# A change to a kernel

A Trainium2 kernel in Tile. Each change is traced through the code before it is run; then its result is given, and at the end why.

## The inputs

From the reference program:

~~~python
D_MODEL = 1024
BATCH = 1
SEQ = 256
DEPTH = 1
M_HEADS = 4
M_HEAD_DIM = D_MODEL // (2 * M_HEADS)
M_CHUNK = 64
CONV_W = 4
A_HEADS = 8
A_KV_GROUPS = 2
A_HPG = A_HEADS // A_KV_GROUPS
A_HEAD_DIM = D_MODEL // (2 * A_HEADS)
CMP_BLOCK = 32
CMP_STRIDE = 16
SEL_BLOCK = 64
SEL_TOP_N = 16
WINDOW = 512
Q_BLOCK = 128
FORCED_BONUS = 1e3
NUM_BUCKETS = 32
MAX_DISTANCE = 128
N_EXPERTS = 32
TOP_K = 4
D_EXPERT = D_MODEL
SWIGLU_LIMIT = 7.0
SWIGLU_ALPHA = 1.702
EXPERT_ROWS = 128
EPS = 1e-6
D_MIX = M_HEADS * M_HEAD_DIM + A_HEADS * A_HEAD_DIM
SPLIT_SIZES = (
    M_HEADS * M_HEAD_DIM,
    M_HEADS * M_HEAD_DIM,
    M_HEADS * M_HEAD_DIM,
    M_HEADS * M_HEAD_DIM,
    M_HEADS,
    M_HEADS,
    A_HEADS * A_HEAD_DIM,
    A_KV_GROUPS * A_HEAD_DIM,
    A_KV_GROUPS * A_HEAD_DIM,
    A_KV_GROUPS * A_HEAD_DIM,
    A_KV_GROUPS * A_HEAD_DIM,
    A_KV_GROUPS * A_HEAD_DIM,
    A_KV_GROUPS * A_HEAD_DIM,
    A_HEADS * 3,
)
D_IN = sum(SPLIT_SIZES)
IDX_DIM = 64
def setup_inputs(seed=0):
    out = dict(first_inputs(seed))
    for name, value in second_inputs(seed + 1).items():
        if name != "x":
            out[name + "_2"] = value
    return out
def setup_inputs(seed=0):
    import zlib
    import numpy as np
    out = dict(_drawn_inputs(seed))
    spreads = {}
    factors = {'g_post_ffn': 4.075,
     'pos_cmp_k': 200.0,
     'b_router': 4.311,
     'b_up': 8.0,
     'b_down': 8.0,
     'ada_b_2': 8.0,
     'q_norm_g_2': 8.0,
     'k_norm_g_2': 8.0,
     'idx_k_ln_g_2': 83.279,
     'idx_k_ln_b_2': 200.0,
     'conv_b_2': 8.0,
     'd_skip_2': 5.772,
     'ssm_norm_g_2': 3.676,
     'a_log_2': 29.384}
    for name, (base, spread) in spreads.items():
        noise = np.random.default_rng([zlib.crc32(name.encode()), seed]).standard_normal(out[name].shape)
        drawn = base * np.exp(spread * noise) if base else spread * noise
        out[name] = jnp.asarray(drawn.astype(out[name].dtype))
    for name, factor in factors.items():
        out[name] = (out[name] * factor).astype(out[name].dtype)
    return out
~~~

## The kernel

This version passes the check below. Parts that the changes do not touch are left out, as marked.

~~~python
import numpy as np
from collections import deque
from contextlib import ExitStack
import concourse.bass as bass
import concourse.tile as tile
from concourse import mybir
F32 = mybir.dt.float32
F32R = mybir.dt.float32r
BF = mybir.dt.bfloat16
I32 = mybir.dt.int32
U32 = mybir.dt.uint32
AF = mybir.ActivationFunctionType
OP = mybir.AluOpType
AX = mybir.AxisListType
PSUM = bass.MemoryType.PSUM
# ... lines 16 to 18 left out
S, D = 256, 1024
# ... lines 20 to 126 left out
NE = 32
class Stream:
    def __init__(self, nc, loads):
        self.nc, self.loads = nc, loads
        self.free, self.tiles, self.next, self.until = deque(), {}, 0, {}
    def add(self, pool, tags, until=None):
# ... lines 133 to 135 left out
    def pump(self):
        while self.free and self.next < len(self.loads):
# ... lines 138 to 140 left out
            a, b, src = self.loads[self.next]
# ... lines 142 to 151 left out
class Flow:
# ... lines 153 to 156 left out
        self.pe, self.engines, self.bias = pe, engines, 0.0
# ... lines 158 to 187 left out
    def halves(self, parts, after=None):
# ... lines 189 to 227 left out
        while any(p is not None for p in self.pend):
# ... lines 229 to 231 left out
    def early(self, blocks, n, bias=0.0, between=None):
# ... lines 233 to 243 left out
        self.bias, b = bias, self.bias
        for w in got:
            w[1]()
        self.bias = b
# ... lines 248 to 250 left out
    def group(self, name, n, products, then, blocks, before=None):
# ... lines 252 to 256 left out
        for j, (parts, after) in enumerate(blocks):
# ... lines 258 to 261 left out
        def run():
            give = lambda: self.done.add(("g", name))
# ... lines 264 to 271 left out
def build(tc, A, out):
    nc = tc.nc
    ACT, SP = nc.scalar, nc.sync
    PE = Load(nc.tensor, PE_PRICES)
    V, G = (Load(e, p, lambda: PE.t) for e, p in ((nc.vector, DVE_PRICES), (nc.gpsimd, POOL_PRICES)))
    top = ExitStack()
    top.enter_context(tc.manual_schedule())
    con = top.enter_context(tc.tile_pool(name="con", bufs=1))
# ... lines 280 to 286 left out
    loads, at = [], {}
    def plan(name, ls):
        at[name] = range(len(loads), len(loads) + len(ls))
# ... lines 290 to 306 left out
        at[n] = []
# ... lines 308 to 424 left out
        V.tensor_scalar(sc, th, 0.5, None, op0=OP.mult)
# ... lines 426 to 441 left out
    def mod_out(t2, out, bias, nq):
        out, bias = (x.rearrange("p (q i) -> p i q", i=4) for x in (out, bias))
# ... lines 444 to 446 left out
    def row_of(out, col, tiles, back=None):
# ... lines 448 to 460 left out
    def norm_rows(xn, x, ss, pool, third=0):
# ... lines 462 to 566 left out
        V.tensor_tensor(ang, ang, nr, op=OP.add)
        V.tensor_scalar(cosin[:, :, 1], ang, PI, -PI, op0=OP.min, op1=OP.max)
        ACT.activation(cosin, cosin, AF.Sin)
    def block2(ss=None):
        bk = ExitStack()
        sb = bk.enter_context(tc.tile_pool(name="b2", bufs=1))
# ... lines 573 to 579 left out
        V.t = G.t = PE.t = 0.0
# ... lines 581 to 584 left out
        if ss is None:
            ss = T("ss4", [128, 2])
# ... lines 587 to 616 left out
        def idx_lane():
# ... lines 618 to 633 left out
            sq = T("kisq", [128, 2, 64])
# ... lines 635 to 711 left out
        def head_norm(t, h0, n, g):
            s2 = T("hn", [128, 2, n], bufs=2, tag=f"hn{n}")
            jk = [T("hjk", [128, 512], bufs=2) for _ in range(2)]
# ... lines 715 to 759 left out
        def att_heads():
            P, M, X = {}, {}, {}
# ... lines 762 to 824 left out
        def cb_lane():
            for q in range(4):
                p = PB("pcb")
                PE.matmul(p[:, 0:256], bcT[:, q, 0:128], bcT[:, 4 + q], start=True, stop=True)
                PE.matmul(p[:, 256:384], bcT[:, q, 128:256], bcT[:, 4 + q, 128:256], start=True, stop=True,
                          skip_group_check=True)
# ... lines 831 to 841 left out
        def xc_lane(g):
            for i in range(2):
# ... lines 844 to 847 left out
                V.tensor_tensor(xc[:, i, 512 * g:512 * g + 512].rearrange("p (h d) -> p h d", h=8),
                                p.rearrange("p (h d) -> p h d", h=8),
                                dt[:, i, 8 * g:8 * g + 8, None].to_broadcast([128, 8, 64]), op=OP.mult)
        def ssm_v(c):
            v = T("sv", [128, 2, 2, 2, 128], F32R, bufs=2)
            for i in range(2):
                G.tensor_tensor(v[:, i], ui[:, None, None, :].to_broadcast([128, 2, 2, 128]),
                                ahl[:, i, :, 2 * c:2 * c + 2, None].to_broadcast([128, 2, 2, 128]), op=OP.mult)
            return v
        def ssm_lane():
# ... lines 858 to 860 left out
            for c in range(16 + 2):
                if c < 16:
# ... lines 863 to 866 left out
                    for j in range(2):
                        PE.matmul(t1[:, 256:512], slr, ahl[:, 0, j, 2 * c:2 * c + 2, None].to_broadcast([128, 2, 128]),
                                  start=j == 0, stop=False, skip_group_check=True)
                        PE.matmul(t1[:, 256:512], onr, vc[:, 1, j].rearrange("p h l -> p (h l)"), start=False, stop=j == 1,
                                  skip_group_check=True)
# ... lines 872 to 879 left out
                if 0 < c < 17:
                    e = E.pop(c - 1)
                    t = Y[c - 1] = PB("pys")
                    for k in range(2):
                        h = 2 * (c - 1) + k
                        o = t[64 * k:64 * k + 64]
                        PE.matmul(o[:, 0:256], xc[:, 0, 64 * h:64 * h + 64], e[:, 0:2, k], start=True, stop=False,
                                  skip_group_check=True)
                        PE.matmul(o[:, 128:256], xc[:, 1, 64 * h:64 * h + 64], e[:, 2, k], start=False, stop=True,
                                  skip_group_check=True)
                yield
                if c < 16:
                    e = E[c]
                    V.tensor_tensor(e, e, cbm[:, c // 4, :, None, :].to_broadcast([128, 3, 2, 128]), op=OP.mult)
# ... lines 894 to 904 left out
        def za_lane(g):
            def f(t, free):
# ... lines 907 to 909 left out
                for c in range(2):
                    ACT.activation(th[c], t[c], AF.Tanh, scale=0.5)
# ... lines 912 to 919 left out
        def ga_lane(g):
            def f(t, free):
# ... lines 922 to 927 left out
                for c in range(2):
                    ACT.activation(v[c], t[c], AF.Tanh, scale=0.5)
# ... lines 930 to 947 left out
        def zs_lane(g):
            def f(t, free):
# ... lines 950 to 954 left out
                for c in range(2):
                    ACT.activation(th[c], t[c], AF.Tanh, scale=0.5)
# ... lines 957 to 962 left out
        def zs_mul(g, th):
# ... lines 964 to 968 left out
            for c in range(2):
                ACT.activation(th[c], v[c], AF.Square)
# ... lines 971 to 973 left out
            for a in range(2):
                for i in range(2):
                    PE.matmul(tq[:, i:i + 1], th[0][:, 256 * a + 128 * i:256 * a + 128 * i + 128], ones[:, 0:1],
                              start=a == 0 and i == 0, stop=a == 1, skip_group_check=True)
# ... lines 978 to 981 left out
            rsqrt(r, q, sb, G)
            yield 2
            lane("c", zs_norm(g, r))
        def zs_norm(g, r):
            tb = PA("prb")
            for i in range(2):
                PE.transpose(tb[:, 128 * i:128 * i + 128], r[:, i:i + 1].to_broadcast([128, 128]), ident)
# ... lines 989 to 996 left out
        def branch(name, src, n, ready, after=None):
            i0, m = at[name][0], len(at[name])
            t, yks = [], []
            def mm(k, m_, w):
# ... lines 1001 to 1005 left out
                for c in range(4):
                    cc = 4 * m_ + c
                    for n_, (wi, hi) in enumerate(PASS):
                        PE.matmul(t[cc // 2][:, 256 * (cc % 2):256 * (cc % 2) + 256], w[wi][:, 128 * c:128 * c + 128],
                                  yk[hi], start=k == 0 and n_ == 0 and cc % 2 == 0, stop=k == n - 1 and n_ == 2,
                                  skip_group_check=True)
                if after and k == n - 1 and m_ == 1:
                    after(t)
            for k in range(n):
                raw = ws.get(i0 + k // 2)
                ready(k)
                yk = cols(src[:, k], sb)
# ... lines 1018 to 1028 left out
        gg = T("gg3", [128, D], tag="cbm")
# ... lines 1030 to 1036 left out
        def merge(k):
# ... lines 1038 to 1040 left out
            ACT.copy(yk[0][:, k], u)
        def mm(k, m_, w):
            if k == 0:
                to.append([(PB if m_ else PA)("pout") for i in range(2)])
            for i in range(2):
                for n_, (wi, hi) in enumerate(PASS):
                    PE.matmul(to[m_][i], yk[hi][:, k, 128 * i:128 * i + 128], w[wi], start=k == 0 and n_ == 0,
                              stop=k == 7 and n_ == 2)
            if k == 7:
                sl = slice(512 * m_, 512 * m_ + 512)
                for i in range(2):
                    y = T("hjk", [128, 512], bufs=2)
                    V.tensor_tensor(y, to[m_][i], gg[:, sl], op=OP.mult)
                    (V if m_ and i else G).tensor_tensor(xt[:, i, sl], xt[:, i, sl], y, op=OP.add)
                    SP.dma_start(ov_[:, i, sl], xt[:, i, sl])
# ... lines 1056 to 1068 left out
    ar = big.enter_context(tc.tile_pool(name="ar", bufs=1))
    AR = lambda j, name, shape, dt=F32: ar.tile(shape, dt, name=name, tag=f"s{j}")
    LAST = at["idx"][0]
    give = lambda *js: ws.add(ar, [f"s{j}" for j in js], LAST)
# ... lines 1073 to 1076 left out
    sb = b1.enter_context(tc.tile_pool(name="b1", bufs=1))
# ... lines 1078 to 1085 left out
    TL = lambda name, shape, dt=F32, bufs=1, tag=None: sb.tile(shape, dt, name=name, tag=tag or name, bufs=bufs)
    T = lambda name, shape, dt=F32, bufs=1, tag=None: se.tile(shape, dt, name=name, tag=tag or name, bufs=bufs)
    ws.add(wA, WA)
    give(10)
# ... lines 1090 to 1097 left out
    silu_c(sb)
    wc = AR(5, "wc", [128, 2, 16, 64])
    kz = AR(7, "pcT", [128, 8, 256])
    pcT = kz
    G.memset(pcT, 0.0)
    xn = AR(2, "xn", [128, 2, D])
    ss = T("ss", [128, 2])
    for i in range(2):
        ACT.activation(xn[:, i], xt[:, i], AF.Square, accum_out=ss[:, i:i + 1])
    norm_rows(xn, xt, ss, sb)
# ... lines 1108 to 1111 left out
    def bu_lane():
        bu, bh = AR(8, "bu", [128, 1024]), AR(9, "bh", [128, 3, 512], BF)
# ... lines 1114 to 1117 left out
        for j in range(3):
# ... lines 1119 to 1123 left out
            if j < 2:
                ACT.copy(bu[:, 512:1024], bh[:, j])
# ... lines 1126 to 1130 left out
        V.tensor_reduce(sel, ident.rearrange("p (g e) -> p e g", g=4), axis=AX.X, op=OP.add)
    t = PY("pmod")
    xT = AR(9, "xTn", [128, 8, 256])
# ... lines 1134 to 1138 left out
    ACT.copy(w8[:, :256], tb[:8, :256])
    d8 = dr.tile([8, 384], F32, name="d8")
    ACT.dma_start(d8, w8)
    for j in range(8):
        mod_part(t, f"ada0{j}", j, 0, 4, j == 0, j == 7)
        if 1 < j < 6:
            for k in (2 * j - 4, 2 * j - 3):
                ev(xT[:, k], xk(k))
    t2 = PB("pmodT")
    m = mod_rows(t, sb)
# ... lines 1149 to 1152 left out
    hs = [AR(3 + j, f"h{j}", [128, 8, 256], F32R) for j in range(2)]
    first = fl.early(blocks("qa", 4), 3)
    hk = h_halves(hs, lambda k: xT[:, k], a1, modc[:, 0:8], lambda: T("hf", [128, 256], bufs=2))
    bias = AR(0, "bias", [128, 8, 256])
    trev = AR(6, "trev", [128, 8, 256])
    def bias_lane():
# ... lines 1159 to 1170 left out
        for j in range(4):
# ... lines 1172 to 1174 left out
            ev(bias[:, 2 * j:2 * j + 2].rearrange("p a b -> p (a b)"), tf)
        done.add("bias")
    kz = AR(1, "kz", [128, 2, 2, 2, 256])
# ... lines 1178 to 1193 left out
    def qa_lane(t, free):
        qo["qa"] = AR(2, "qo", [128, 2, 1024])
        qaT = qo["q"] = qo["qa"][:, 0].rearrange("p (c t) -> p c t", c=4)
        for c in range(2):
            ACT.activation(qaT[:, 2 * c:2 * c + 2].rearrange("p a b -> p (a b)"), t[c], AF.Copy, scale=0.125)
        yield
    def kv_blocks():
        for j, (p, after) in enumerate(blocks("kva", 2)):
# ... lines 1202 to 1209 left out
    def kv_lane(t, free):
        for br in range(2):
            src = t[1][:, 256 * br:256 * br + 256]
            for g in range(2):
                for o in range(2):
                    (ACT.copy if o else V.tensor_copy)(kz[64 * o:64 * o + 64, br, o, g], src[64 * g:64 * g + 64])
            yield
        for i in range(2):
            ev(vtok[:, :, i], t[2 + i][:, :256].rearrange("p (b d) -> p b d", b=2))
            ACT.activation(gate[:, i], t[2 + i][:, 256:280], AF.Tanh, scale=0.5)
        lane("a", att_lane())
        yield
        V.tensor_scalar(gate, gate, 0.5, 0.5, op0=OP.mult, op1=OP.add)
        for i, n in enumerate(("pos_k", "pos_v")):
            for g in range(2):
                for b in range(2):
                    base = t[0][64 * g:64 * g + 64, 256 * i + b:256 * i + b + 1]
                    v = bass.AP(tensor=base.tensor, offset=base.offset, ap=[list(base.ap[0]), [2, 16], [16, 15]])
                    V.tensor_tensor(xcmp[i][64 * b:64 * b + 64, :, g], v,
                                    par(n)[64 * b:64 * b + 64, :, None].to_broadcast([64, 16, 15]), op=OP.add)
# ... lines 1230 to 1232 left out
    def cmp_lane():
# ... lines 1234 to 1238 left out
        for l in range(16):
            PE.matmul(t[:30, 64:128], xcmp[1][:, l].rearrange("p g i -> p (g i)"), wc[:, 1, l], start=l == 0, stop=l == 15,
                      skip_group_check=True)
# ... lines 1242 to 1247 left out
        N = (7, 15)
        tt = [t[:, 128 * i:128 * i + 120].rearrange("p (h s) -> p h s", h=8) for i in range(2)]
        for i in range(2):
            for c in range(4):
                PE.matmul(tt[i][:, 2 * c:2 * c + 2, :N[i]], qo["q"][:, c, 128 * i:128 * i + 128],
                          kcz[:, :, 15 * (c // 2):15 * (c // 2) + N[i]], start=i == 0 and c == 0, stop=True,
                          skip_group_check=True)
# ... lines 1255 to 1257 left out
        R = range(2)
        wide = lambda i, j: mx[:, i, j, :, None].to_broadcast([128, 8, N[i]])
        for i in R:
            V.tensor_tensor(s[i], tt[i][:, :, :N[i]], bias[:, :, 31 + 128 * (1 - i)::16][:, :, :N[i]], op=OP.add)
        for i in R:
            V.tensor_reduce(mx[:, i, 0], s[i], axis=AX.X, op=OP.max)
        V.tensor_scalar(mx[:, :, 0], mx[:, :, 0], -1.0e20, None, op0=OP.max)
        for i in R:
            V.tensor_tensor(s[i], s[i], wide(i, 0), op=OP.subtract)
        yield
        for i in R:
            ACT.activation(s[i], s[i], AF.Exp)
        yield
        for i in R:
            V.tensor_reduce(mx[:, i, 1], s[i], axis=AX.X, op=OP.add)
# ... lines 1273 to 1275 left out
        for i in R:
            for g in range(2):
                V.tensor_tensor(sc_[i][:, 4 * g:4 * g + 4, 15 * g:15 * g + N[i]], s[i][:, 4 * g:4 * g + 4],
                                wide(i, 2)[:, 4 * g:4 * g + 4], op=OP.mult)
        yield
        for i in R:
# ... lines 1282 to 1289 left out
    def att_lane():
        units = [(h, br) for h in range(8) for br in range(2)]
        n = len(units)
        P, M, S, W, X = {}, {}, {}, {}, {}
        ty = None
        qaT = qo["q"]
        for k in range(n + 3):
            u = k - 3
            if 0 <= u:
# ... lines 1299 to 1303 left out
                pT = X.pop(u)
                PE.matmul(o[:, 0:256], vtok[:, br, 0, 64 * g:64 * g + 64], pT[:, 0:256], start=br == 0, stop=False,
                          skip_group_check=True)
                PE.matmul(o[:, 128:256], vtok[:, br, 1, 64 * g:64 * g + 64], pT[:, 256:384], start=False, stop=False,
                          skip_group_check=True)
# ... lines 1309 to 1313 left out
            if k < n:
                h, br = units[k]
                t = S[k] = PA("psc")
                PE.matmul(t[:, 0:128], qaT[:, h // 2, 0:128], kz[:, br, h % 2, h // 4, 0:128], start=True, stop=True)
                PE.matmul(t[:, 128:384], qaT[:, h // 2, 128:256], kz[:, br, h % 2, h // 4, :], start=True, stop=True,
                          skip_group_check=True)
            if 0 <= k - 1 < n:
                m = M[k - 1]
                for i, (a, b) in enumerate(((0, 128), (128, 384))):
                    ACT.activation(P[k - 1][:, a:b], P[k - 1][:, a:b], AF.Exp, bias=m[:, i:i + 1], accum_out=m[:, 2 + i:3 + i])
            if 0 <= u and units[u][0] % 2 and units[u][1]:
# ... lines 1325 to 1327 left out
                for hh in (h - 1, h):
                    PE.matmul(ty[64 * (hh % 2):64 * (hh % 2) + 64, 0:256], vcm, pcT[:, hh], start=False, stop=True,
                              skip_group_check=True)
            yield
            if k < n:
                h, br = units[k]
                t = S.pop(k)
                m = M[k] = T("mx", [128, 6], bufs=3)
                p = P[k] = T("P", [128, 384], bufs=3)
                V.tensor_tensor_reduce(p[:, 0:128], t[:, 0:128], bias[:, h, 128:256], op0=OP.add, op1=OP.max, scale=1.0,
                                       scalar=-3.0e38, accum_out=m[:, 0:1])
                V.tensor_tensor_reduce(p[:, 128:384], t[:, 128:384], bias[:, h], op0=OP.add, op1=OP.max, scale=1.0,
                                       scalar=-3.0e38, accum_out=m[:, 1:2])
                V.tensor_scalar(m[:, 0:2], m[:, 0:2], -1.0, None, op0=OP.mult)
            if 0 <= k - 1 < n:
# ... lines 1343 to 1345 left out
                for i, (a, b) in enumerate(((0, 128), (128, 384))):
# ... lines 1347 to 1349 left out
            if 0 <= k - 2 < n:
                x = X[k - 2] = T("pT", [128, 384], bufs=2)
                ACT.copy(x, W.pop(k - 2)[:, :384])
# ... lines 1353 to 1357 left out
    def put_y(c, v):
        if yc[0] is None:
            yc[:] = [AR(8 + j, f"yc{j}", [128, 8, 256], F32R) for j in range(2)]
        n = v.shape[-1]
        o = 0
        ACT.copy(yc[0][:, c, o:o + n], v)
        V.tensor_tensor(yc[1][:, c, o:o + n], v, yc[0][:, c, o:o + n], op=OP.subtract)
        done.add(("y", c))
    qk = AR(6, "qk", [128, 8, 256])
# ... lines 1367 to 1373 left out
    def o_lane(t, free):
        qo["o"] = og = qo["qa"][:, 1].rearrange("p (i d) -> p i d", i=2)
        for i in range(2):
            ACT.activation(og[:, i], t[i], AF.Tanh, scale=0.5)
        yield
        G.tensor_scalar(og, og, 0.5, 0.5, op0=OP.mult, op1=OP.add)
# ... lines 1380 to 1383 left out
    def if_products(t, w, j):
        for k in range(8):
            for n, (wi, hi) in enumerate(PASS):
                PE.matmul(t[0][:64, :256], w[wi][:, 64 * k:64 * k + 64], hs[hi][:, k], start=k == 0 and n == 0,
                          stop=k == 7 and n == 2)
    def if_lane(t, free):
        while "pcT" not in done:
            yield
        gr = AR(5, "gr", [4, 8, 256])
        bif = par("b_if")
        ig, fx, u, z, z2, s_, cum, am = (gr[:, i] for i in range(8))
        grs["R"] = ig
# ... lines 1396 to 1400 left out
        ACT.activation(u, u, AF.Exp, scale=-1.0)
        yield
        V.tensor_scalar(z, u, 2.0, None, op0=OP.add)
        V.reciprocal(z, z)
        G.tensor_tensor(z, z, u, op=OP.mult)
        yield from log1p_from(s_, z, z2, G)
        G.tensor_scalar(fx, fx, 0.0, None, op0=OP.min)
        yield
        G.tensor_scalar(s_, s_, -2.0, None, op0=OP.mult)
        G.tensor_tensor(fx, s_, fx, op=OP.add)
# ... lines 1411 to 1415 left out
        V.tensor_tensor(am, ig, cum, op=OP.subtract)
        V.tensor_tensor_scan(ig, am, z, -3.0e38, OP.max, OP.add)
        V.tensor_tensor(cum, cum, ig, op=OP.add)
        yield
        t = PB("pam")
        for j, src in enumerate((am, cum)):
            for i in range(2):
                PE.transpose(t[:, (2 * j + i) * 4:(2 * j + i) * 4 + 4], src[:, 128 * i:128 * i + 128], ident[:4, :4])
        yield
        V.tensor_copy(acol.rearrange("p a b -> p (a b)"), t[:, 0:8])
        ACT.activation(emc.rearrange("p a b -> p (a b)"), t[:, 8:16], AF.Exp, scale=-1.0)
    fin = {}
    def mlstm_lane():
# ... lines 1429 to 1431 left out
        ig = grs["R"]
        for hp in range(2):
            tb = PB("pRb")
            for j in range(2):
                h = 2 * hp + j
                PE.matmul(tb[:, 256 * j:256 * j + 256], ident[0:4, h:h + 1].to_broadcast([4, 128]), ig, start=j == 0, stop=True,
                          skip_group_check=True)
            yield
            if hp:
                give(5)
# ... lines 1442 to 1449 left out
            ACT.activation(w, w, AF.Exp, scale=-1.0)
            for j in range(2):
# ... lines 1452 to 1454 left out
                PE.matmul(tq[:, 256:384], qk[:, 4 + h, 128:256], qk[:, h, 128:256], start=True, stop=True, skip_group_check=True)
# ... lines 1456 to 1463 left out
                PE.matmul(nm[:, 1], w[:, j, 128:256], vext[:, 0, h], start=True, stop=False, skip_group_check=True)
                PE.matmul(nm[:, 1], w[:, j, 256:384], vext[:, 1, h], start=False, stop=True, skip_group_check=True)
# ... lines 1466 to 1478 left out
        for h in range(4):
            sl = slice(128 * h, 128 * h + 128)
            (G if h % 2 else V).tensor_tensor(ym[:, :, sl], ym[:, :, sl], og[:, :, sl], op=OP.mult)
# ... lines 1482 to 1488 left out
        fin["t"] = AR(6, "fin", [128, 1536])
        yield from row_of(fin["t"][:, 0:1024], ggc, at_once(PB))
    ggc = TL("ggc", [128, 8])
    a2 = con.tile([128, 8], F32, name="a2")
    b2 = modc[:, 24:32]
# ... lines 1494 to 1497 left out
    def ada_lane(owner, js, t):
        k = MODS[js[0]][:-1]
        if js[0] in (0, 8, 12, 16):
            mrow[k] = mod_rows(t, sb)
# ... lines 1502 to 1509 left out
        out, bias, lo = {"ada1": (modc[:, 16:32], "b_ada", 16), "ada2": (modc[:, 32:40], "b_ada", 32),
                         "ada3": (modc[:, 40:48], "b_ada", 40), "mod1": (mod2c[:, 16:24], "ada_b2", 16)}[k]
        w = out.shape[1]
        mod_out(t2, out, par(bias)[:, lo:lo + w], w // 4)
        done.add(("g", k))
        if k == "ada1":
            V.tensor_tensor(ggc, modc[:, 16:24], par("g_post_mix"), op=OP.mult)
        if k == "ada2":
            V.scalar_tensor_tensor(a2, modc[:, 32:40], 1.0, par("g_pre_ffn"), op0=OP.add, op1=OP.mult)
            V.tensor_tensor(wra, wr, a2[:, :, None].to_broadcast([128, 8, 32]), op=OP.mult)
# ... lines 1520 to 1533 left out
    def along(n, before=None):
        steps = ada(n)
        def f(j):
            if j - 1 in AFTER[n]:
                next(steps)
            if before:
                before(j)
        return f, steps
    lane("a", bias_lane())
    def group(n, kind, q, f, before=None):
        b, steps = along(n, before)
        fl.group(n, 2, kind, (q, f), first if n == "qa" else blocks(n, 4), b)
        for _ in steps:
# ... lines 1547 to 1552 left out
    until(lambda: "bias" in done)
# ... lines 1554 to 1559 left out
    fl.plain(lambda: give(3, 4))
    t = []
    def wo(k, m_, first, last, w):
# ... lines 1563 to 1565 left out
        for i in range(2):
            for n, (wi, hi) in enumerate(PASS):
# ... lines 1568 to 1583 left out
    R = range(2)
    sq, ss, rs = TL("sq1", [128, 4]), TL("ss1", [128, 2]), TL("rs1", [128, 2])
    gg1 = fin["t"][:, 0:1024]
    xq = AR(2, "xq", [128, 2, D])
    for i in R:
        for m in R:
            ACT.activation(fin["t"][:, 1024:1536], t[2 * i + m], AF.Square, accum_out=sq[:, 2 * i + m:2 * i + m + 1])
            V.tensor_tensor(xq[:, i, 512 * m:512 * m + 512], t[2 * i + m], gg1[:, 512 * m:512 * m + 512], op=OP.mult)
    tl = PB("pbrow")
    acc(tl[:, 0:32], [(b2[:, k:k + 1].to_broadcast([128, 128]), wr[:, k]) for k in range(8)])
    V.tensor_reduce(ss, sq.rearrange("p (i m) -> p i m", m=2), axis=AX.X, op=OP.add)
    rstd(rs, ss)
# ... lines 1596 to 1601 left out
    for i in R:
        V.scalar_tensor_tensor(xt[:, i], xq[:, i], rs[:, i:i + 1], xt[:, i], op0=OP.mult, op1=OP.add)
        ACT.activation(xq[:, i], xt[:, i], AF.Square, accum_out=s2[:, i:i + 1])
    x2T = AR(1, "x2T", [128, 8, 256])
    for i in R:
        for k0 in (0, 4):
            tp = PA("px2T")
            for k in range(4):
                PE.transpose(tp[:, 128 * k:128 * k + 128], xt[:, i, 128 * (k0 + k):128 * (k0 + k) + 128], ident)
            (ACT.copy if k0 else V.tensor_copy)(x2T[:, k0:k0 + 4, 128 * i:128 * i + 128],
# ... lines 1612 to 1616 left out
    for k in range(8):
        o = 32 * (k % 4)
        PE.matmul(tl[o:o + 32, 0:256], wra[:, k], x2T[:, k], start=k < 4, stop=k >= 4, skip_group_check=True)
    late = AR(7, "late", [128, 1760])
    lp = late[:, 0:256]
    ACT.copy(lp, tl[:, 0:256])
    tl = PA("plog2")
    for i in R:
        PE.matmul(tl[:, 32 * i:32 * i + 32], lp[:, 128 * i:128 * i + 128], sel, start=i == 0, stop=True, skip_group_check=True)
    mod0(M0[0], M0[1])
    pos = con.tile([128, 2, 32], F32, name="pos")
# ... lines 1628 to 1635 left out
    for i in R:
        V.scalar_tensor_tensor(lg[:, i], tl[:, 32 * i:32 * i + 32], r2[:, i:i + 1], brow, op0=OP.mult, op1=OP.add)
    for i in R:
        V.max(mx[:, i], lg[:, i])
    for i in R:
        V.max_index(ix[:, i], mx[:, i], lg[:, i])
    V.tensor_copy(ixf, ix)
    wide = [128, 2, 4, 32]
    V.tensor_tensor(hit, cs("iota32")[:, None, None, :].to_broadcast(wide), ixf[:, :, 0:4, None].to_broadcast(wide), op=OP.is_equal)
    with nc.allow_low_precision(reason="ones and zeros"):
        V.tensor_reduce(member, hit.rearrange("p i j e -> p i e j"), axis=AX.X, op=OP.add)
    tp = PB("ppos")
    PE.matmul(tp[:, 0:32], us16, member[:, 0], start=True, stop=True)
    PE.matmul(tp[:, 32:64], ones16, member[:, 0], start=True, stop=False, skip_group_check=True)
    PE.matmul(tp[:, 32:64], us16, member[:, 1], start=False, stop=True, skip_group_check=True)
    tc_ = PA("pcnt")
    acc(tc_[:1, 0:32], [(ones16[:, 0:1], member[:, i]) for i in R])
    xn = xq
    xh = [AR(8 + i, f"xh{i}", [128, 2, D], F32R) for i in R]
    for i in R:
        ACT.activation(xh[0][:, i], xt[:, i], AF.Copy, scale=r2[:, i:i + 1])
        V.tensor_scalar(xn[:, i], xt[:, i], r2[:, i:i + 1], None, op0=OP.mult)
    V.scalar_tensor_tensor(pos, tp[:, 0:64].rearrange("p (i e) -> p i e", i=2), 1.0, member, op0=OP.add, op1=OP.mult)
    V.tensor_scalar(pos, pos, -1.0, None, op0=OP.add)
    V.tensor_copy(counts, tc_[:1, 0:32])
    V.tensor_reduce(cmf, tc_[:1, 0:32], axis=AX.X, op=OP.max)
    V.tensor_copy(cmax, cmf)
    for e, c in ((V, slice(0, 512)), (G, slice(512, 1024))):
        e.tensor_tensor(xh[1][:, :, c], xn[:, :, c], xh[0][:, :, c], op=OP.subtract)
    mod0(M0[1], 8)
    bd, gT = late[:32, 0:D], late[:32, D:D + 256]
    ACT.dma_start(bd, A["b_down"])
    mrow = mod_rows(tm, sb)
    t2 = PB("pmodT")
    mod_T(mrow, t2)
    mod_out(t2, mod2c[:, 0:16], par("ada_b2")[:, 0:16], 4)
    b1.close()
    mo = ExitStack()
    sb = mo.enter_context(tc.tile_pool(name="mo", bufs=1))
    pa = mo.enter_context(tc.tile_pool(name="pa", bufs=1, space=PSUM))
    ps = mo.enter_context(tc.tile_pool(name="pm", bufs=2, space=PSUM))
    PU = lambda name: ps.tile([128, 512], F32, name=name, tag="u", bufs=1)
    PM = lambda name: ps.tile([128, 512], F32, name=name, tag="m")
    PO = lambda name: ps.tile([128, 512], F32, name=name, tag="o", bufs=1)
    yacc = [[pa.tile([128, 512], F32, name=f"yacc{i}{n}") for n in range(2)] for i in range(2)]
# ... lines 1681 to 1705 stand in the diff
        V.tensor_scalar(sm[:, :, 0:1], mx[:, :, 0:1], -1.0, None, op0=OP.mult)
        for i in range(2):
            ACT.activation(pr[:, i], mx[:, i, 0:4], AF.Exp, bias=sm[:, i, 0:1], accum_out=sm[:, i, 1:2])
        V.reciprocal(sm[:, :, 1:2], sm[:, :, 1:2])
        V.tensor_tensor(pr, pr, sm[:, :, 1:2].to_broadcast([128, 2, 4]), op=OP.mult)
        V.tensor_tensor(hit, hit, pr[:, :, :, None].to_broadcast(wide), op=OP.mult)
        V.tensor_reduce(gates, hit.rearrange("p i j e -> p i e j"), axis=AX.X, op=OP.add)
        V.tensor_scalar(ghalf, gates, 0.5, None, op0=OP.mult)
        yield
        tg = PM("pgT")
        for i in range(2):
            PE.transpose(tg[:32, 128 * i:128 * i + 128], gates[:, i], ident)
        ACT.copy(gT, tg[:32, :256])
        yield
        for i in range(2):
            for n in range(2):
                PE.matmul(yacc[i][n], gT[:, 128 * i:128 * i + 128], bd[:, 512 * n:512 * n + 512], start=True, stop=False,
                          skip_group_check=True)
        yield
    def up_bias(e, U):
        for q in range(4):
            PE.matmul(U[32 * q:32 * q + 32], e96[:, e:e + 1].to_broadcast([96, 32]),
                      bu3.rearrange("p (b c) -> p b c", b=2)[:, :, 256 * q:256 * q + 256], start=True, stop=False,
                      skip_group_check=True)
    def up_k(U, x, k, wt):
        for q in range(4):
            PE.matmul(U[32 * q:32 * q + 32], x, wt.rearrange("p a (b c) -> p (a b) c", b=2)[:, :, 256 * q:256 * q + 256],
                      start=False, stop=k == 7, skip_group_check=True)
    def swiglu(U, act, lc, th):
        V.tensor_scalar(act, U[:, 0:256], 7.0, None, op0=OP.min)
        V.tensor_scalar(lc, U[:, 256:512], -7.0, 7.0, op0=OP.max, op1=OP.min)
        ACT.activation(th, act, AF.Tanh, scale=0.5 * 1.702)
        V.scalar_tensor_tensor(act, th, 1.0, act, op0=OP.add, op1=OP.mult)
        V.scalar_tensor_tensor(act, lc, 1.0, act, op0=OP.add, op1=OP.mult)
    def act_T(act, dst):
        t = PM("paT")
        for c in range(2):
            PE.transpose(t[:, 128 * c:128 * c + 128], act.rearrange("p (f c) -> p c f", c=2)[:, c], ident)
        ACT.copy(dst, t[:, :256].rearrange("p (c s) -> p c s", c=2))
    def slots(e, s0, tag, bufs=1):
        gt = sb.tile([128, 2, 128], F32, name="gt", tag="gt" + tag)
        for i in range(2):
            V.tensor_scalar(gt[:, i].rearrange("p (r w) -> p r w", r=4), iota[:, None, s0:s0 + 32].to_broadcast([128, 4, 32]),
                            pos[:, i, e:e + 1], ghalf[:, i, e:e + 1], op0=OP.is_equal, op1=OP.mult)
        yield
        t = PM("pG")
        for i in range(2):
            PE.transpose(t[:, 128 * i:128 * i + 128], gt[:, i], ident)
        g = sb.tile([128, 256], F32, name=tag, tag=tag, bufs=bufs)
        V.tensor_copy(g, t[:, :256])
        yield g
    def down(aT, wd):
        t = PM("pY")
        for k in range(8):
            h, c = divmod(k, 2)
            for q in range(4):
# ... lines 1762 to 1787 stand in the diff
        for k in range(8):
            for j, (h, i) in enumerate(((0, 0), (1, 0), (0, 1), (1, 1))):
                PE.matmul(t[:, 32 * k:32 * k + 32], xh[h][:, i, 128 * k:128 * k + 128], So[:, i],
                          start=k == 0 and j == 0, stop=j == 3, skip_group_check=True)
        for k in range(8):
            src, c = t[:, 32 * k:32 * k + 32], slice(k, k + 1)
            if k % 2:
                ACT.activation(x[:, k], src, AF.Identity, bias=b2[:, c], scale=a2[:, c])
            else:
                V.tensor_scalar(x[:, k], src, a2[:, c], b2[:, c], op0=OP.mult, op1=OP.add)
        return x
    def chunk_up(e, x, wu, act, P=PO):
        U = P("pUo")
        up_bias(e, U)
        for k in range(8):
            up_k(U, x(k), k, wu(k))
        lc, th = (sb.tile([128, 256], F32, name=n, tag=n) for n in ("lco", "tho"))
        swiglu(U, act, lc, th)
    def chunk_down(e, b, act, wd):
        gl_ = slots(e, 32 * b, "Go")
        next(gl_)
        a = sb.tile([128, 2, 128], F32, name="aTo", tag="aTo")
        act_T(act, a)
        g = next(gl_)
        y_out(down(a, wd), yz[2])
        scatter(g, yz[2])
    hints = (ET.PE,)
    def announce(what, e):
        tc.mark_branch_hint_location(f"{what}{e}", hint=rv[e] > 32, engines=hints)
# ... lines 1817 to 1823 stand in the diff
            with tc.If(rv[e] > 64):
                chunk_down(e, 2, ov[:, 2 * (e % 2) + 1], wd)
            chunk_down(e, 1, ov[:, 2 * (e % 2)], wd)
    def far(e, r, b=3):
        with tc.If(r > 32 * b):
            x = gather_chunk(e, b)
            def weights(src, k):
                t = AR(3 + k % 2, "wf", [128, 2048])
                v = t.rearrange("p (a b) -> p a b", a=src[0])
# ... lines 1833 to 1856 stand in the diff
        if e < NE:
            i0 = at[f"up{e}"][0]
# ... lines 1859 to 1865 stand in the diff
            announce("up", e)
            act, lc, th = (sb.tile([128, 256], F32, name=n, tag=n, bufs=b) for n, b in (("act", 2), ("lc", 1), ("th", 1)))
            if e:
                gs = slots(e - 1, 0, "G", 2)
# ... lines 1870 to 1880 stand in the diff
                    rv[e + 1] = counted(e + 1)
            swiglu(U, act, lc, th)
            if e > 8:
                next(tb, None)
            over_up(e, wu, xT)
            if e == NE - 1:
                announce("down", e)
            for j in range(8):
                ws.done(i0 + j)
        if e:
            d0 = at[f"down{e - 1}"][0]
            wd = [ws.get(d0 + k) for k in range(4)]
            if e == NE:
                gs = slots(e - 1, 0, "G", 2)
                next(gs)
                g = next(gs)
                over_down(e - 1, wd)
                tc.mark_branch_hint_location("far", hint="LikelyTaken", engines=hints)
            else:
                announce("down", e - 1)
            y_out(down(aT[e - 1], wd), yz[e % 2])
        if e < NE:
            aT[e] = sb.tile([128, 2, 128], F32, name="aT", tag="aT", bufs=2)
            act_T(act, aT[e])
        if e:
            scatter(g, yz[e % 2])
            if e < NE:
# ... lines 1908 to 1915 stand in the diff
            far(e, nc.values_load(counts[0:1, e:e + 1], engines=many, min_val=0, max_val=256))
    sq, ss, rs = (sb.tile([128, n], F32, name=f"{m}3") for m, n in (("sq", 4), ("ss", 2), ("rs", 2)))
    yg = AR(8, "yg", [128, 2, D])
    jk = AR(0, "jk", [128, D])
    s3 = con.tile([128, 2], F32, name="ss4")
    for n in (1, 0):
        for i in range(2):
            sl = slice(512 * n, 512 * n + 512)
            ACT.activation(jk[:, 0:512], yacc[i][n], AF.Square, accum_out=sq[:, 2 * i + n:2 * i + n + 1])
            V.tensor_tensor(yg[:, i, sl], yacc[i][n], gg2[:, sl], op=OP.mult)
    V.tensor_reduce(ss, sq.rearrange("p (i m) -> p i m", m=2), axis=AX.X, op=OP.add)
    rstd(rs, ss)
    for i in R:
        V.scalar_tensor_tensor(xt[:, i], yg[:, i], rs[:, i:i + 1], xt[:, i], op0=OP.mult, op1=OP.add)
        ACT.activation(jk, xt[:, i], AF.Square, accum_out=s3[:, i:i + 1])
    mo.close()
    bx.close()
    big.close()
    block2(s3)
    top.close()
_OUT = ((1, 256, 1024), "float32")
def kernel(**inputs):
    import concourse.bacc as bacc
    from concourse.bass_utils import run_bass_kernel_spmd as run
    nc = bacc.Bacc("TRN2", target_bir_lowering=False, num_devices=1)
    arrays, aps = {}, {}
    for name, a in prep(inputs).items():
        arrays[f"in_{name}"] = a
        aps[name] = nc.dram_tensor(f"in_{name}", a.shape, mybir.dt.from_np(a.dtype), kind="ExternalInput").ap()
    out = nc.dram_tensor("out_0", _OUT[0][1:], mybir.dt.from_np(np.dtype(_OUT[1])), kind="ExternalOutput").ap()
# ... lines 1946 to 1949 left out
~~~

## The check

Each version is built for the chip and then run in the instruction-level simulator with its race detector on. The run must end, and the outputs must be finite and agree with the reference within bounds. A version can fail by a data race, a semaphore race, a deadlock, NaN or inf, wrong values, a read of memory that it has not written, or a refusal by the build. The simulator fills memory that was never written with NaN and refuses most reads of bytes that still belong to an earlier tile. Tile gives a tile its slot at its first write; tiles of one tag take their slots in the order in which the code first writes them, while other ready work may be reordered; a deadlock over slots is found when the kernel is built.

## Change 1, to the kernel above

~~~diff
--- before.py
+++ after.py
@@ -1681,25 +1681,24 @@
     give(6, 2)
     iota = cs("iota")
     rv = {}
-    def gather(x, e0, n):
-        S_ = sb.tile([128, 2, n, 64], F32R, name="S", tag="S")
+    def gather(x, x3, e0):
+        S_ = sb.tile([128, 2, 384], F32R, name="S", tag="S")
         for i in range(2):
-            V.tensor_tensor(S_[:, i], iota[:, None, 0:64].to_broadcast([128, n, 64]),
-                            pos[:, i, e0:e0 + n, None].to_broadcast([128, n, 64]), op=OP.is_equal)
-        for k0 in range(0, 8, 2):
+            for s0, w, o in ((0, 64, 0), (64, 32, 256)):
+                V.tensor_tensor(S_[:, i, o:o + 4 * w].rearrange("p (e s) -> p e s", e=4),
+                                iota[:, None, s0:s0 + w].to_broadcast([128, 4, w]),
+                                pos[:, i, e0:e0 + 4, None].to_broadcast([128, 4, w]), op=OP.is_equal)
+        for k in range(8):
             t = PM("pga")
-            for k in range(2):
-                for j, (h, i) in enumerate(((0, 0), (1, 0), (0, 1), (1, 1))):
-                    PE.matmul(t[:, 256 * k:256 * k + 64 * n], xh[h][:, i, 128 * (k0 + k):128 * (k0 + k) + 128],
-                              S_[:, i].rearrange("p e s -> p (e s)"), start=k == 0 and j == 0, stop=j == 3,
-                              skip_group_check=True)
-            for k in range(2):
-                src = t[:, 256 * k:256 * k + 64 * n].rearrange("p (e s) -> p e s", e=n)
-                c = slice(k0 + k, k0 + k + 1)
-                if k:
-                    ACT.activation(x[:, :n, k0 + k], src, AF.Identity, bias=b2[:, c], scale=a2[:, c])
+            for j, (h, i) in enumerate(((0, 0), (1, 0), (0, 1), (1, 1))):
+                PE.matmul(t[:, 0:384], xh[h][:, i, 128 * k:128 * k + 128], S_[:, i], start=j == 0, stop=j == 3)
+            c = slice(k, k + 1)
+            for o, n, d in ((0, 64, x), (256, 32, x3)):
+                src = t[:, o:o + 4 * n].rearrange("p (e s) -> p e s", e=4)
+                if (n == 64) == (k % 2 == 0):
+                    V.tensor_scalar(d[:, :, k], src, a2[:, c], b2[:, c], op0=OP.mult, op1=OP.add)
                 else:
-                    V.tensor_scalar(x[:, :n, k0 + k], src, a2[:, c], b2[:, c], op0=OP.mult, op1=OP.add)
+                    ACT.activation(d[:, :, k], src, AF.Identity, bias=b2[:, c], scale=a2[:, c])
             yield
     def gates_lane():
         pr, sm = sb.tile([128, 2, 4], F32, name="pr"), sb.tile([128, 2, 2], F32, name="sm")
@@ -1762,26 +1761,21 @@
                 PE.matmul(t[32 * q:32 * q + 32, 0:256], aT[:, c, 32 * h:32 * h + 32],
                           wd[k // 2][:, k % 2, 256 * q:256 * q + 256], start=k == 0, stop=k == 7, skip_group_check=True)
         return t
-    yz = [sb.tile([128, 512], F32, name=f"yz{j}") for j in range(3)]
-    for y in yz:
-        G.memset(y, 0.0)
+    yz = [sb.tile([128, 256], F32, name=f"yz{j}") for j in range(3)]
     def y_out(t, y):
-        for q in range(4):
-            o, c = 32 * q, 256 * (q % 2)
-            (ACT.copy if q % 2 else V.tensor_copy)(y[o:o + 32, c:c + 256], t[o:o + 32, 0:256])
+        ACT.copy(y[:, 0:128], t[:, 0:128])
+        V.tensor_copy(y[:, 128:256], t[:, 128:256])
     def scatter(g, y):
-        for i in range(2):
-            for n in range(2):
-                o = slice(64 * n, 64 * n + 64)
-                PE.matmul(yacc[i][n], g[o, 128 * i:128 * i + 128], y[o], start=False, stop=False, skip_group_check=True)
-    ov = AR(1, "ov", [128, 8, 256])
-    xo = sb.tile([128, 8, 32], F32, name="xo")
-    def third(e):
-        with tc.If(rv[e] > 64):
-            gather_chunk(e, 2)
+        for r in range(2):
+            for q in range(4):
+                i, o = (q + r) % 2, slice(32 * q, 32 * q + 32)
+                PE.matmul(yacc[i][q // 2][:, 256 * (q % 2):256 * (q % 2) + 256], g[o, 128 * i:128 * i + 128], y[o],
+                          start=False, stop=False, skip_group_check=True)
+    ovx = AR(1, "ov", [128, 8, 256])
+    ov, xT3 = ovx[:, 0:4], ovx[:, 4:8].rearrange("p e (k s) -> p e k s", k=8)
     def gather_chunk(e, b):
-        So = sb.tile([128, 2, 32], F32R, name="So", tag="So")
-        x = xo
+        So = sb.tile([128, 2, 384], F32R, name="So", tag="S")[:, :, 0:32]
+        x = xT3[:, 0]
         for i in range(2):
             V.tensor_scalar(So[:, i], iota[:, 32 * b:32 * b + 32], pos[:, i, e:e + 1], None, op0=OP.is_equal)
         t = PM("pgo")
@@ -1817,7 +1811,7 @@
     def over_up(e, wu, xT):
         with tc.If(rv[e] > 32, label=f"up{e}"):
             with tc.If(rv[e] > 64):
-                chunk_up(e, lambda k: xo[:, k], wu, ov[:, 2 * (e % 2) + 1], PM)
+                chunk_up(e, lambda k: xT3[:, e % 4, k], wu, ov[:, 2 * (e % 2) + 1], PM)
             chunk_up(e, lambda k: xT[:, e % 4, k, 32:64], wu, ov[:, 2 * (e % 2)])
     def over_down(e, wd):
         with tc.If(rv[e] > 32, label=f"down{e}"):
@@ -1833,24 +1827,23 @@
                 SP.dma_start(v, src[2])
                 return v
             lu, ld = block_loads(A["w_up"][e], 0, 2048, 1), down_tiles(e)
-            chunk_up(e, lambda k: x[:, k], lambda k: weights(lu[k], k), ov[:, 4])
+            chunk_up(e, lambda k: x[:, k], lambda k: weights(lu[k], k), ov[:, 0])
             wf = {}
             class Late:
                 def __getitem__(self, k):
                     if k not in wf:
                         wf[k] = weights(ld[k], k)
                     return wf[k]
-            chunk_down(e, b, ov[:, 4], Late())
+            chunk_down(e, b, ov[:, 0], Late())
             if b < 7:
                 far(e, r, b + 1)
     aT = {}
     gl, tb = gates_lane(), tables(sb)
     counted = lambda e: nc.values_load(counts[0:1, e:e + 1], engines=(ET.PE, ET.Activation, ET.DVE), min_val=0, max_val=256)
     rv[0] = counted(0)
-    third(0)
     for e in range(NE + 1):
         if e == NE - 1:
-            gg2, ggc = AR(7, "gg2", [128, D]), sb.tile([128, 8], F32, name="ggc2")
+            gg2, ggc = sb.tile([128, D], F32, name="gg2"), sb.tile([128, 8], F32, name="ggc2")
             V.tensor_tensor(ggc, modc[:, 40:48], par("g_post_ffn"), op=OP.mult)
             for _ in row_of(gg2, ggc, at_once(PM)):
                 pass
@@ -1859,7 +1852,7 @@
             steps = iter(())
             if e % 4 == 0:
                 xT = AR(0, "xT", [128, 4, 8, 64])
-                steps = gather(xT, e, min(4, NE - e))
+                steps = gather(xT, xT3, e)
                 next(steps)
             U = PU("pU")
             up_bias(e, U)
@@ -1870,11 +1863,12 @@
                 next(gs)
             wu = lambda k: ws.get(i0 + k)
             for k in range(8):
-                if k % 2 == 0:
-                    next(steps, None)
+                next(steps, None)
                 up_k(U, xT[:, e % 4, k, 0:32], k, wu(k))
                 if e == 0 and k < 3:
                     next(gl)
+                    if k == 2:
+                        give(7)
                 if e and k == 2:
                     g = next(gs)
                 if k == 3 and e < NE - 1:
@@ -1908,8 +1902,6 @@
                 over_down(e - 1, wd)
             for k in range(4):
                 ws.done(d0 + k)
-        if e < NE - 1:
-            third(e + 1)
     many = (ET.PE, ET.Activation, ET.DVE, ET.SP)
     with tc.If(nc.values_load(cmax[0:1, 0:1], engines=many, min_val=0, max_val=256) > 96, label="far"):
         for e in range(NE):
~~~

### Trace

1. The hunks in order.
- `gather`: `S_` goes from [128,2,n,64] to [128,2,384] F32R, tag "S". It takes one "m" PSUM tile per k, columns 0:384, and has two evacuations, into `x` and `x3`. It now has 8 yields instead of 4.
- `yz`: [128,256], no memset. `y_out` splits by columns over ACT and V. `scatter` becomes 8 matmuls on 32-row tiles into `yacc`.
- `ovx` in slot s1 is split into `ov` (0:4) and `xT3` (4:8). `xo` and `third` go. `So` moves to tag "S".
- `over_up` reads `xT3[:, e % 4, k]`.
- `far` uses `ov[:, 0]` instead of `ov[:, 4]`.
- `third(0)` is removed. `gg2` moves from s7 to pool `mo`.
- `next(steps)` runs on every k. `give(7)` comes at e=0, k=2.
- `third(e + 1)` is removed.

2. Shapes in `gather`. For (0,64,0), `S_[:, i, 0:256]` holds 4 experts × slots 0..63. For (64,32,256), `S_[:, i, 256:384]` holds 4 experts × slots 64..95. All 384 columns are written for both i before the matmul reads `S_[:, i]`. `iota` at 64:96 is in range, since `gather_chunk` reads `iota[:, 32 * b:32 * b + 32]` up to b=7. NE=32, so e0+4 ≤ 32. The output of 384 fp32 is 1536 bytes, inside one bank. `start=j == 0` opens one group per tile, and four products accumulate.

3. Evacuation in `gather`. For k=0, n=64 gives (True)==(True), so V writes `x`; n=32 gives ACT. For k=1 the engines swap. `d[:, :, k]` is [128,4,64] for `xT` and [128,4,32] for `xT3`, and these match `src`. `ovx[:, 4:8]` is [128,4,256], split as 8×32. Do V and ACT reading one bank collide? The Trainium skill, "PSUM — Partial Sum Buffer", states that two engines on one bank and quadrant collide, reads included. Tile serializes same-bank pairs of two different engines within a tile, so these two reads are ordered. The same holds for the new `y_out`.

4. Pacing. `next(steps)` before the loop produces column 0. At loop k the call produces column k+1, and `up_k` reads column k, which already exists. At k=6 column 7 is produced. At k=7 the generator ends and the default `None` is returned. Every column is written before it is read.

5. Lifetime of `xT3`. `over_up(e)` reads `xT3[:, e % 4, k]` in the same trip as or after the gather at e0. The next gather, at e0+4, overwrites it only after `over_up(e0+3)`, by a tracked dependency on tile `ovx`. `ov` indices `2 * (e % 2)` and `+1` reach 3, inside 0:4. In `far`, `xT3[:, 0]` and `ov[:, 0]` are written before they are read, after the loop's last users. `So` under tag "S" has only columns 0:32 written, and only those are read.

6. Removal of the memset on `yz`. `down` writes `t[32q:32q+32, 0:256]` for all four q. `y_out` copies columns 0:128 and 128:256 on all 128 partitions, so `y` is fully written. No zero padding is read any more.

7. Values in `scatter`. Quadrant q of `y` holds slot s and output columns 256q:256q+256. `g` repeats the slots four times (`r=4` in `slots`). The destination is `yacc[i][q // 2]`, column half q%2, which is columns 256q of D. With i=(q+r)%2, each pair (q,i) occurs exactly once over r=0,1. The `gates_lane` matmul with `start=True` set the bits over all 512 columns, so `start=False` adds. The arithmetic equals the old form.

8. Row tiles and banks in `scatter`. `g[o]` and `y[o]` start at partition 32q with K=32, so each matmul is row tile q. The output spans M=128, all four quadrants. Each `yacc[i][n]` is [128,512] fp32, one bank. The issue sequence is:
- r=0: q0 → yacc[0][0] 0:256; q1 → yacc[1][0] 256:512; q2 → yacc[0][1] 0:256; q3 → yacc[1][1] 256:512.
- r=1: q0 → yacc[1][0] 0:256; q1 → yacc[0][0] 256:512; q2 → yacc[1][1] 0:256; q3 → yacc[0][1] 256:512.

Within one round the four banks differ. Across rounds each bank is written by two row tiles:
- yacc[0][0] by tile 0 (instruction 1) and tile 1 (instruction 6).
- yacc[1][0] by tile 1 (instruction 2) and tile 0 (instruction 5).
- yacc[0][1] by tile 2 (3) and tile 3 (8).
- yacc[1][1] by tile 3 (4) and tile 2 (7).

In the old code bank `yacc[i][n]` was written only from rows 64n:64n+64, one row tile per bank, so this pairing is new.

9. Is a pair ordered? The Trainium skill, "PSUM — Partial Sum Buffer", states that different row tiles may not access one bank at the same time, that software must synchronize them, and that such writes raise the collision error. Tile gives two TensorE instructions only queue order, which does not suffice across row tiles. The pairs write disjoint columns, and no wait is added.

One argument closes part of it. The Trainium skill, "TensorE: Matmul & The Clock Gate", says matmuls start and end in program order, and those on different row groups overlap with starts a few ns apart. Instruction 5 shares row tile 0 with instruction 1 and cannot stream until tile 0 is free. That orders 6 after 1 in practice, because 6 starts after 5. It does not order 5 after 2. Instruction 5 waits only for tile 0. Instruction 2, on tile 1, started after instruction 1 and ends after it, so it can still be writing yacc[1][0] when instruction 5 begins on that bank. Instructions 4 (tile 3) and 7 (tile 2) on yacc[1][1] have the same shape: 7 needs only tile 2, freed by 3, while 4 ends later. No semaphore lies between the rounds; `skip_group_check=True` concerns the accumulation group only. This pair is unordered on the first call, `scatter(g, yz[e % 2])` at e=1, which is outside any `If`.

10. `give(7)` and `late`. Slot s7 holds `bd` and `gT`. `gates_lane` has three yields, and the third `next(gl)` at k=2 issues the matmuls reading `gT` and `bd`; `give(7)` follows them. Other views into `late` past column 1280 are defined in lines that are left out. `gg2` no longer claims s7, so the weight stream and `gg2` do not compete for it.

11. Space in `mo`, per partition. Tag "S" grows from 2048 to 3072 bytes (+1024). `yz` shrinks from 6144 to 3072 (−3072). `xo` is gone (−1024), the "So" tag is gone (−256) and `gg2` adds 4096. The net change is +768 bytes. The total cannot be formed from the printed lines. PSUM tags and counts are unchanged.

12. Weighing. Shapes, values, pacing and first writes close in steps 2 to 7. The open item is step 9: writes from row tiles 1 and 0 into yacc[1][0], and from tiles 3 and 2 into yacc[1][1], held apart only by queue order. It is met at the first `scatter`, on every schedule. The alternation of i separates the banks within a round but not across the two rounds. The smaller risks are the 768 extra bytes and a slot conflict after `give(7)`. The forecast is a PSUM bank conflict reported as a data race.

Verdict before the run: it fails with a data race (chance of passing: 36 in 100).

### Result

The version failed with a data race.

~~~text
PsumBankConflict: PSUM bank conflict (core 0): PE WRITE(yacc10_2454) and the earlier PE WRITE(yacc10_2454) both use PSUM bank 2, partitions 0-31, and nothing orders them: the earlier instruction is PE instruction #1299 and engine PE is only synchronized with PE instructions through #1295. PSUM collision: two Tensor Engine matmuls from different row tiles (stationary operands at SBUF partitions 32 and 0, tiling mode 32x128) write the same PSUM bank quadrant (partitions 0-127 and 0-127) without ordering. The PE array runs different row tiles of one tiling mode concurrently; on trn2 this is NRT error 1004 (PSUM_COLLISION) at 4 or more fp32 columns per matmul and silently wrong sums at 1-2 columns.
Prior Instruction I-2947 :  PE Matmult out=[dt.float32@yacc10_2454_set+256:[[512, 128], [1, 256]]] in=[dt.float32@yz1_2461_set+8192:[[256, 32], [1, 256]], dt.float32@G_2758_set+8320:[[256, 32], [1, 128]]] start_tensor_calc=False stop_tensor_calc=False tile_size=(32, 128) tile_position=(32, 0) 
Current Instruction I-2950 :  PE Matmult out=[dt.float32@yacc10_2454_set:[[512, 128], [1, 256]]] in=[dt.float32@yz1_2461_set:[[256, 32], [1, 256]], dt.float32@G_2758_set+128:[[256, 32], [1, 128]]] start_tensor_calc=False stop_tensor_calc=False tile_size=(32, 128) tile_position=(0, 0) 
~~~

## Trying a fix

Step 9 found it: I-2947 is row tile 1 into `yacc10` from column 256, I-2950 row tile 0 at column 0, on bank 2 without a wait. The repair gives each quadrant its own accumulator bank holding both halves `i`; more banks are unavailable.

~~~diff
--- before.py
+++ after.py
@@ -1678,5 +1678,5 @@
     PM = lambda name: ps.tile([128, 512], F32, name=name, tag="m")
     PO = lambda name: ps.tile([128, 512], F32, name=name, tag="o", bufs=1)
-    yacc = [[pa.tile([128, 512], F32, name=f"yacc{i}{n}") for n in range(2)] for i in range(2)]
+    yacc = [pa.tile([128, 512], F32, name=f"yacc{q}") for q in range(4)]
     give(6, 2)
     iota = cs("iota")
@@ -1718,6 +1718,7 @@
         yield
         for i in range(2):
-            for n in range(2):
-                PE.matmul(yacc[i][n], gT[:, 128 * i:128 * i + 128], bd[:, 512 * n:512 * n + 512], start=True, stop=False,
+            for q in range(4):
+                PE.matmul(yacc[q][:, 256 * i:256 * i + 256], gT[:, 128 * i:128 * i + 128],
+                          bd[:, 256 * q:256 * q + 256], start=i == 0, stop=False,
                           skip_group_check=True)
         yield
@@ -1767,8 +1768,8 @@
         V.tensor_copy(y[:, 128:256], t[:, 128:256])
     def scatter(g, y):
-        for r in range(2):
+        for i in range(2):
             for q in range(4):
-                i, o = (q + r) % 2, slice(32 * q, 32 * q + 32)
-                PE.matmul(yacc[i][q // 2][:, 256 * (q % 2):256 * (q % 2) + 256], g[o, 128 * i:128 * i + 128], y[o],
+                o = slice(32 * q, 32 * q + 32)
+                PE.matmul(yacc[q][:, 256 * i:256 * i + 256], g[o, 128 * i:128 * i + 128], y[o],
                           start=False, stop=False, skip_group_check=True)
     ovx = AR(1, "ov", [128, 8, 256])
@@ -1907,14 +1908,14 @@
         for e in range(NE):
             far(e, nc.values_load(counts[0:1, e:e + 1], engines=many, min_val=0, max_val=256))
-    sq, ss, rs = (sb.tile([128, n], F32, name=f"{m}3") for m, n in (("sq", 4), ("ss", 2), ("rs", 2)))
+    sq, ss, rs = (sb.tile([128, n], F32, name=f"{m}3") for m, n in (("sq", 8), ("ss", 2), ("rs", 2)))
     yg = AR(8, "yg", [128, 2, D])
     jk = AR(0, "jk", [128, D])
     s3 = con.tile([128, 2], F32, name="ss4")
-    for n in (1, 0):
+    for q in (3, 2, 1, 0):
         for i in range(2):
-            sl = slice(512 * n, 512 * n + 512)
-            ACT.activation(jk[:, 0:512], yacc[i][n], AF.Square, accum_out=sq[:, 2 * i + n:2 * i + n + 1])
-            V.tensor_tensor(yg[:, i, sl], yacc[i][n], gg2[:, sl], op=OP.mult)
-    V.tensor_reduce(ss, sq.rearrange("p (i m) -> p i m", m=2), axis=AX.X, op=OP.add)
+            sl, src = slice(256 * q, 256 * q + 256), yacc[q][:, 256 * i:256 * i + 256]
+            ACT.activation(jk[:, 0:256], src, AF.Square, accum_out=sq[:, 4 * i + q:4 * i + q + 1])
+            V.tensor_tensor(yg[:, i, sl], src, gg2[:, sl], op=OP.mult)
+    V.tensor_reduce(ss, sq.rearrange("p (i m) -> p i m", m=4), axis=AX.X, op=OP.add)
     rstd(rs, ss)
     for i in R:
~~~

Each accumulator bank now takes `scatter` writes from one row tile only, so queue order suffices. The seeding matmul uses `start=i == 0`: a second start would clear the first half's bits. Four PSUM banks stay four; `sq` grows by 16 bytes per partition. The seed itself comes from row tile 0, but earlier than the waits for `g` and `y`, and the failing run passed that point. Unseen later faults, such as `give(7)`, remain the main risk. Chance of passing: 82 in 100.

The patched version passed the check.

The run confirms that the conflict is gone and the outputs agree; the patched version was not run on a chip. The patch cures the fault: each bank of `yacc` now receives `scatter` from one row tile, with no wait added. It gives up the alternation of `i`, and the final evacuation takes eight smaller passes per engine. The seed in `gates_lane`, from row tile 0 into all four banks, still relies on waits before `scatter`. No hunk was tested alone.

## Why change 1 failed

The rule is the one that step 9 takes from the PSUM skill page, and the message repeats it: two row tiles of one tiling mode must not write one PSUM bank quadrant unordered, and queue order does not separate them.

The earlier `scatter` was safe because its writes to bank `yacc[i][n]` always took rows `64 * n` onward.

A chip would be harmed: at 256 columns per matmul, the skill page and the message both give error 1004 (not run on a chip).

The trace in hindsight. Steps 8 and 9 decided it, naming the reported pair: matmuls 2 and 5 on `yacc[1][0]`; `yz1` fits e=1.

Step 8's "written only from rows 64n:64n+64" is false beyond `scatter`: `gates_lane` also writes each bank, from `late[:32]`.

Step 9's "orders 6 after 1 in practice" was a guess; the message settles nothing there. Its second pair (4 and 7, `yacc[1][1]`) goes unreported and is absent from the patched version.

Step 10 rested on left-out views of `late`. Step 11's +768 bytes recounts correctly. The build succeeded, so space and slot deadlock are closed; the patched version keeps `give(7)` and ran clean in the simulator.

To carry over. When matmuls are split into row tiles, list for each quadrant of a PSUM bank which operand start partitions write it between waits.
